# A change to a kernel

A Trainium2 kernel in raw Bass. Each change is traced through the code before it is run; then its result is given, and at the end why.

## The inputs

From the reference program:

~~~python
D_MODEL = 2048
BATCH = 1
SEQ = 512
DEPTH = 1
DEC_BATCH = 8
DEC_SEQ = 4
PAST_LEN = 2048
PAGE_SIZE = 128
MIX_WIDTH = D_MODEL
MLA_WIDTH = MIX_WIDTH // 2
CMLP_WIDTH = MIX_WIDTH - MLA_WIDTH
V_HEAD = 128
MLA_HEADS = MLA_WIDTH // V_HEAD
QK_NOPE = 128
QK_ROPE = 64
Q_RANK = 512
KV_RANK = 256
CHUNK = 128
CMLP_GW = 128
CMLP_GROUPS = CMLP_WIDTH // CMLP_GW
D_IN = Q_RANK + KV_RANK + QK_ROPE + 2 * CMLP_WIDTH
MEM_LEN = 256
MEM_HEADS = 4
MEM_HD = 128
MEM_INNER = MEM_HEADS * MEM_HD
D_FF = 4 * D_MODEL
Q_BLOCK = 128
ROPE_THETA = 10000.0
EPS = 1e-6
MLA_SCALE = (QK_NOPE + QK_ROPE) ** -0.5
kernel_name = 'hymba_mla_chunkmlp_decoder_step'
~~~

The reference program's inputs, by name, type and shape:

~~~text
x_prompt: float32 [1, 512, 2048]
x_sample: float32 [8, 4, 2048]
cache_kv_latent: float32 [1, 160, 128, 256]
cache_k_rope: float32 [1, 160, 128, 64]
cache_mem_k: float32 [1, 8, 256, 4, 128]
cache_mem_v: float32 [1, 8, 256, 4, 128]
page_table: int32 [8, 16]
mem_prompt: float32 [1, 256, 2048]
norm_mix_g: float32 [1, 2048]
w_in: float32 [1, 2048, 2880]
q_norm_g: float32 [1, 512]
w_q_up: float32 [1, 512, 1536]
kv_norm_g: float32 [1, 256]
w_uk: float32 [1, 256, 8, 128]
w_uv: float32 [1, 256, 8, 128]
v_norm_g: float32 [1, 1024]
w_spatial: float32 [1, 8, 128, 128]
b_spatial: float32 [1, 8, 128]
attn_out_g: float32 [1, 1024]
cmlp_out_g: float32 [1, 1024]
w_out: float32 [1, 2048, 2048]
norm_mem_g: float32 [1, 2048]
mem_in_g: float32 [1, 2048]
w_mem_q: float32 [1, 2048, 512]
w_mem_k: float32 [1, 2048, 512]
w_mem_v: float32 [1, 2048, 512]
w_mem_o: float32 [1, 512, 2048]
norm_ffn_g: float32 [1, 2048]
w_ffn_up: float32 [1, 2048, 8192]
w_ffn_down: float32 [1, 8192, 2048]
final_norm_g: float32 [2048]
~~~

## The kernel

This version passes the check below. Parts that the changes do not touch are left out, as marked.

~~~python
from contextlib import ExitStack
import concourse.bass as bass
from concourse import mybir
F32 = mybir.dt.float32
F32R = mybir.dt.float32r
I32 = mybir.dt.int32
ALU = mybir.AluOpType
ACT = mybir.ActivationFunctionType
AX = mybir.AxisListType.X
P = 128
D = 2048
KD = D // P
NP, NB, TS = 512, 8, 4
NS = NB * TS
TOK = NP + NS
HALF = TOK // 2
HEADS, ROPE, RT = 8, 64, 2
PAST, PAGE = 2048, 128
PAGES = PAST // PAGE
QUART = PAGES // 4
MEM, MH = 256, 4
MB = MEM // P
FFN_CHUNKS, CHUNK_TILES = 8, 8
EPS = 1e-6
MLA_SCALE = float((128 + ROPE) ** -0.5)
MEM_SCALE = float(128 ** -0.5)
PASSES = ((0, 0), (0, 1), (1, 0))
Z_Q, Z_KV, Z_PE, Z_V, Z_U, Z_TILES = 0, 4, 6, 7, 15, 23
U_IN, U_MEMK, U_MEMV = 0, 46, 54
U_QUP, U_KV, U_OUT, U_MEMQ, U_MEMO, U_FFN = 62, 68, 72, 104, 112, 120
UNITS = U_FFN + FFN_CHUNKS * 32
# ... lines 32 to 41 left out
GAINS = {}
# ... lines 43 to 48 left out
C_ID, C_ONE, C_COS, C_SIN = 0, 128, 256, 256 + TOK
C_CAUSAL = C_SIN + TOK
C_TRIL = C_CAUSAL + 128
C_BLOCK = C_TRIL + 128
C_NEW = C_BLOCK + NS
N_CONST = C_NEW + NB * NS
class Chain:
    def __init__(self, eng, sem):
        self.eng, self.sem, self.n, self.loop = eng, sem, 0, None
    def __call__(self, ins):
        ins.then_inc(self.sem, 1)
        self.n += 1
        self.eng.wait_ge(self.sem, self.n if self.loop is None else self.loop + self.n)
    def enter(self, i, per):
        self.base, self.per, self.n0 = self.n, per, self.n
        self.loop, self.n = i * per + self.base, 0
# ... lines 65 to 71 stand in the diff
        ARENA = 16512
        del arena
        at_end = [ARENA]
        def place(name, shape, dt, at):
            size = 4
            for s in shape[1:]:
                size *= s
            assert at % 32 == 0 and at + size <= 229344, (name, at, size)
            return nc.alloc_sbuf_tensor_at(name, shape, dt, offset=at)
        def fixed(name, shape, dt=F32):
            t = place(name, shape, dt, at_end[0])
            size = 4
            for s in shape[1:]:
                size *= s
            at_end[0] += (size + 31) // 32 * 32
            return t
        def sem(name):
            return ctx.enter_context(nc.semaphore(name))
        RAW = fixed("raw", [P, 4, 8, 128])
# ... lines 91 to 99 stand in the diff
        PES = fixed("k_rope_sample", [ROPE, NS])
        KNAT = fixed("latent_sample_rows", [NS, RT * 128])
        HM = fixed("head_max", [P, 4])
        HN = fixed("head_bias", [P, 4])
        HS = fixed("head_sum", [P, 4])
# ... lines 105 to 118 stand in the diff
        T = TOK * 4
        XG = place("xg", [P, 2, KD, TOK], F32R, TB)
        Z = place("z", [P, Z_TILES, TOK], F32, TB + 32 * T)
        X = place("x", [P, KD, TOK], F32, TB + 32 * T)
# ... lines 123 to 131 left out
        KVH = place("latent_split", [P, 2, RT, TOK], F32R, TB + 50176)
        PEH = place("k_rope_split", [P, 2, NP], F32R, TB + 58880)
        VT = place("v_rows", [P, 4, 1024], F32, TB)
        VTS = place("v_rows_sample", [NS, 1024], F32, TB + 16384)
        Q = place("q_heads", [P, 12, TOK], F32, TB + 60 * T)
# ... lines 137 to 143 stand in the diff
        VH = place("v_head_split", [P, 2, 4, 128], F32R, TB + 24576)
        NAT = place("page_rows", [P, PAGES, 256], F32, TB + 28672)
        PTH = []
        off = 45056
# ... lines 148 to 154 stand in the diff
        QM = place("mem_q", [P, MH, TOK], F32, TB + 48 * T)
        QMH = [place(f"mem_q_split{s}", [P, 2, NP], F32R, TB + 113152 + 4096 * s) for s in range(2)]
        PTM = place("mem_probs_t", [P, 2, MB, NP], F32R, TB + 121344)
        KMR = place("mem_k_raw", [P, MH, MEM], F32, TB + 129536)
# ... lines 159 to 161 left out
        CK = place("cache_k_sb", [P, NB, MH, MEM], F32, TB)
        CV = place("cache_v_sb", [P, NB, MB, 512], F32, TB + 32768)
# ... lines 164 to 167 left out
        PSUM = ctx.enter_context(nc.psum_tensor("psum", [P, 8, 512], F32))
        ident, ones = C[:, C_ID:C_ID + 128], C[:, C_ONE:C_ONE + 128]
        P_AT = (0, 128, 384, 768)
        ld_c, ld_g, ld_m, ld_sp, ld_uk, ld_uv, ld_x2, ld_mk, ld_ck, ld_pg = [
# ... lines 172 to 178 stand in the diff
        vch = sem("vector_steps")
        xg_hi, xg_lo = sem("split_hi"), sem("split_lo")
        sq, added, stat_sum, root, rstd = [sem(n) for n in "squared added squares_summed rooted rstd_ready".split()]
        eps_ok = sem("eps_ready")
        m_scaled, m_hi, m_lo = sem("mem_scaled"), sem("mem_hi"), sem("mem_lo")
        q_n, kv_n, pe_n, v_n = sem("q_normed"), sem("latent_normed"), sem("k_rope_ready"), sem("v_normed")
        gelu = sem("gelu_done")
        pj_hi, pj_lo = sem("proj_hi"), sem("proj_lo")
        tr, tr_out = sem("transposed"), sem("transposed_out")
# ... lines 188 to 200 stand in the diff
        msc, mnb, mex, mpn, mpt, mpth, mptl, mpv, mo = [
            sem(n) for n in ("mem_scored mem_bias_ready mem_exp mem_probs_ready mem_probs_t mem_probs_t_hi "
                             "mem_probs_t_lo mem_valued mem_head_out").split()]
        cs = sem("mem_sample_pe")
        cd = sem("mem_sample_dve")
        ca = sem("mem_sample_act")
        oh, olo = sem("mem_out_hi"), sem("mem_out_lo")
        fsq = sem("ffn_squared")
        ks_ok, half_used, sum_ok = sem("sample_latents_kept"), sem("unit_half_used"), sem("residual_squares_summed")
        h_lo = sem("ffn_hidden_lo")
# ... lines 211 to 249 stand in the diff
            sp.wait_ge(st_y, 64)
        @block.gpsimd
        def _(pool):
            pool.sem_inc(w_lo, 4)
            with pool.Fori(0, UNITS // 4) as i:
                for s in range(4):
                    pool.wait_ge(w_hi, i * 4 + (s + 1))
                    nc.gpsimd.tensor_tensor(HL[s % 2][:, 1, :, :], RAW[:, s, :, :], HL[s % 2][:, 0, :, :].bitcast(F32),
                                            ALU.subtract).then_inc(w_lo, 1)
# ... lines 259 to 264 stand in the diff
            act.dma_start(C[:, :], consts).then_inc(ld_c, 16)
            act.dma_start(MR[:, :, :], mem_t).then_inc(ld_m, 16)
            act.dma_start(PTAB[:, :], pages).then_inc(ld_pg, 16)
            act.dma_start(WT[:, :, :], w_sp_t).then_inc(ld_sp, 16)
            act.dma_start(W4[:, :, :], w_sp_4).then_inc(ld_sp, 16)
            act.dma_start(BS[:, :, :], b_sp).then_inc(ld_sp, 16)
            def hi(n):
                act.wait_ge(ld_w[n % 4], 16 * (n // 4 + 1))
                if n >= 2:
                    act.wait_ge(w_used, n - 1)
                nc.scalar.copy(HL[n % 2][:, 0, :, :], RAW[:, n % 4, :, :]).then_inc(w_hi, 1)
            def hi_loop(i, k, first, per=4):
                n = first + k
                act.wait_ge(ld_w[n % 4], (i * (per // 4) + (n // 4 + 1)) * 16)
                act.wait_ge(w_used, i * per + (n - 1))
                nc.scalar.copy(HL[n % 2][:, 0, :, :], RAW[:, n % 4, :, :]).then_inc(w_hi, 1)
            def square(name, k, src, w=TOK):
                if k == 0:
# ... lines 283 to 285 left out
                    nc.scalar.activation(ACC[:, 0:w], src, ACT.Square).then_inc(sq, 1)
# ... lines 287 to 291 left out
                nc.scalar.activation(TMP[k % 2][:, 0:w], src, ACT.Square).then_inc(sq, 1)
            def sqrt(name, dst, bank, width, w, free):
# ... lines 294 to 296 left out
                if w == TOK:
                    src = PSUM[:, bank:bank + 2, 0:HALF]
                    out = dst[:, :].rearrange("p (a n) -> p a n", a=2)
                else:
                    src, out = PSUM[:, bank, 0:w], dst[:, 0:w]
                nc.scalar.activation(out, src, ACT.Sqrt, bias=EPSC[:, 0:1], scale=1.0 / width).then_inc(root, 1)
            act.wait_ge(ld_g, 16)
            for k in range(KD):
                act.wait_ge(ld_x[k // 4], 16)
                nc.scalar.activation(XG[:, 0, k, :], X[:, k, :], ACT.Copy, scale=G[:, k:k + 1]).then_inc(xg_hi, 1)
# ... lines 307 to 358 left out
            def proj_hi(dst, src, ready, value):
                act.wait_ge(ready, value)
                nc.scalar.copy(dst, src).then_inc(pj_hi, 1)
# ... lines 362 to 369 left out
            act.dma_start(kv_t, Z[:, Z_KV:Z_KV + RT, :]).then_inc(st_out, 16)
            act.dma_start(pe_t, Z[0:ROPE, Z_PE, :]).then_inc(st_out, 16)
# ... lines 372 to 377 left out
            act.dma_start(WUK[:, :, :], w_uk_t).then_inc(ld_uk, 16)
# ... lines 379 to 393 left out
            sqrt("c", RX, 6, 1024, TOK, [(kv_n, 2)])
            for n in range(66, 72):
                hi(n)
            act.wait_ge(qabs_out, 2)
# ... lines 398 to 406 stand in the diff
                        last = nc.scalar.activation(PR[:, P_AT[qb]:P_AT[qb] + n], PSUM[:, qb, 0:n], ACT.Exp,
# ... lines 408 to 421 stand in the diff
                    act.wait_ge(pvs, NB + 1)
                nc.scalar.copy(XG[:, 0, k, :], Z[:, Z_U + k, :]).then_inc(a_hi, 1)
            act.wait_ge(uvs_out, 1)
            for k in range(8):
                square("a", k, Q[:, k, :])
            sqrt("a", RX, 6, 1024, TOK, [(c_n, 8)])
            hi(74)
            for k in range(8):
                act.wait_ge(a_n, k + 1)
                nc.scalar.copy(XG[:, 0, 8 + k, :], Q[:, k, :]).then_inc(a_hi, 1)
            act.wait_ge(a_lo, 16)
            act.dma_start(X[:, :, :], x_t).then_inc(ld_x2, 16)
# ... lines 434 to 442 left out
            def split_hi(name, first):
                for k in range(KD):
                    act.wait_ge(w_used, first)
                    act.wait_ge(t_out, {"x2": G_MEMQ, "x3": G_FFN}[name])
                    nc.scalar.activation(XG[:, 0, k, :], X[:, k, :], ACT.Copy,
                                         scale=G[:, GAINS[name] + k:GAINS[name] + k + 1]).then_inc(xg_hi, 1)
            split_hi("x2", U_MEMQ)
            act.wait_ge(ld_mk, 32)
            nc.scalar.copy(KMH[:, 0, :, :], KMR[:, :, :]).then_inc(kmh, 1)
            hi(106)
            nc.scalar.copy(VMH[:, 0, :, :], VMR[:, :, :]).then_inc(kmh, 1)
# ... lines 454 to 460 left out
            for h in range(MH):
# ... lines 462 to 464 left out
                nc.scalar.copy(QMH[h % 2][:, 0, :], QM[:, h, 0:NP]).then_inc(qmh, 1)
                act.wait_ge(mnb, h + 1)
                for qb in range(4):
                    last = nc.scalar.activation(PM[:, qb, :], PSUM[:, qb, 0:MEM], ACT.Exp, bias=HN[:, qb:qb + 1],
                                                scale=MEM_SCALE, accum_out=HS[:, qb:qb + 1])
                last.then_inc(mex, 1)
                for mb in range(MB):
                    act.wait_ge(mpt, 2 * h + mb + 1)
                    nc.scalar.copy(PTM[:, 0, mb, :], PSUM[:, 4 + mb, :]).then_inc(mpth, 1)
            act.wait_ge(cd, 3)
            nc.scalar.activation(PMS[:, 0:256], PMS[:, 0:256], ACT.Exp, scale=MEM_SCALE).then_inc(ca, 1)
            for k in range(MH):
                act.wait_ge(cd, 6)
                nc.scalar.copy(OMH[:, 0, k, :], QM[:, k, :]).then_inc(oh, 1)
# ... lines 479 to 507 left out
        def _(dve):
            step = Chain(dve, vch)
            tt, ts, stt = nc.vector.tensor_tensor, nc.vector.tensor_scalar, nc.vector.scalar_tensor_tensor
# ... lines 511 to 564 left out
            def rope(t):
# ... lines 566 to 653 left out
            for j in range(2, 12):
                q_out(j)
                if j == 5:
                    invert("c", RX)
                    for k in range(8):
                        g = GAINS["c"] + k
                        stt(Z[:, Z_U + k, :], Z[:, Z_U + k, :], G[:, g:g + 1], RX[:, :], ALU.mult, ALU.mult)\
                            .then_inc(c_n, 1)
            dve.wait_ge(t_out, G_QUP + 12)
            dve.wait_ge(st_out, 48)
            for h in range(4):
                dve.wait_ge(sc, h + 1)
                g = G_KV + h
                nc.vector.tensor_copy(KK[:, h, :], PSUM[:, 2 * (g % 2), :]).then_inc(t_out, 1)
            for j in range(2):
                rope(Q[:, 8 + j, :]).then_inc(q_ready, 1)
                dve.wait_ge(q_ready, j + 1)
            for kb in range(4):
                dve.wait_ge(sc, 5 + kb)
                g = G_KV + 4 + kb
                nc.vector.tensor_copy(VV[:, kb, 0:512], PSUM[:, 2 * (g % 2), :]).then_inc(t_out, 1)
            for j in range(2, 4):
                rope(Q[:, 8 + j, :]).then_inc(q_ready, 1)
                dve.wait_ge(q_ready, j + 1)
            for h in range(4, 8):
                dve.wait_ge(sc, 9 + h - 4)
                g = G_KV + 8 + h - 4
                nc.vector.tensor_copy(KK[:, h, :], PSUM[:, 2 * (g % 2), :]).then_inc(t_out, 1)
            for kb in range(4):
                dve.wait_ge(sc, 13 + kb)
# ... lines 684 to 690 left out
            for h in range(HEADS):
                src = Q[ROPE * (h % 2):ROPE * (h % 2) + ROPE, 8 + h // 2, NP:TOK].rearrange("p (b t) -> p b t", b=NB)
                last = nc.vector.tensor_copy(QRS[:, :, h, :], src)
            step(last)
            nc.vector.memset(PTH[3][:, 0, 0:128].bitcast(F32), 0.0)
            step(nc.vector.memset(PTH[3][:, 1, 0:128].bitcast(F32), 0.0))
            dve.wait_ge(qabs_out, 2)
            dve.wait_ge(t_out, G_KV + 16)
            def stage_qk(h, pair, hp, link):
                r = slice(ROPE * hp, ROPE * hp + ROPE)
# ... lines 701 to 781 stand in the diff
                tt(XG[:, 1, k, :], Z[:, Z_U + k, :], XG[:, 0, k, :].bitcast(F32), ALU.subtract).then_inc(a_lo, 1)
            dve.wait_ge(uvs, 1)
            nc.vector.tensor_copy(Q[:, 0:HEADS, NP:TOK], PSUM[:, 4, 0:HEADS * NS].rearrange("p (h s) -> p h s", h=HEADS))\
                .then_inc(uvs_out, 1)
            accumulate("a")
            invert("a", RX)
            for k in range(8):
                g = GAINS["a"] + k
                stt(Q[:, k, :], Q[:, k, :], G[:, g:g + 1], RX[:, :], ALU.mult, ALU.mult).then_inc(a_n, 1)
            for k in range(8):
                dve.wait_ge(a_hi, 9 + k)
                tt(XG[:, 1, 8 + k, :], Q[:, k, :], XG[:, 0, 8 + k, :].bitcast(F32), ALU.subtract).then_inc(a_lo, 1)
            def residual_loop(first_g, done, units_per_pair, trips, tiles=2):
                with dve.Fori(0, trips) as i:
                    step.enter(i, 2 * tiles)
                    for k in range(tiles):
# ... lines 798 to 801 left out
                        tt(x2, x2, banks(g), ALU.add).then_inc(t_out, 1)
# ... lines 803 to 812 left out
            dve.sem_inc(sum_ok, 1)
            split_lo("x2", 16)
            dve.wait_ge(kmh, 1)
            tt(KMH[:, 1, :, :], KMR[:, :, :], KMH[:, 0, :, :].bitcast(F32), ALU.subtract).then_inc(kml, 1)
            dve.wait_ge(kmh, 2)
            tt(VMH[:, 1, :, :], VMR[:, :, :], VMH[:, 0, :, :].bitcast(F32), ALU.subtract).then_inc(kml, 1)
            invert("x2", RX)
            for h in range(MH):
                g = G_MEMQ + h
                dve.wait_ge(w_used, U_MEMQ + 2 * h + 2)
                tt(two(QM[:, h, :]), banks(g), two(RX[:, :]), ALU.mult).then_inc(t_out, 1)
            for h in range(MH):
# ... lines 825 to 829 left out
                ts(HN[:, :], HM[:, :], -MEM_SCALE, None, ALU.mult).then_inc(mnb, 1)
# ... lines 831 to 846 left out
            ts(MDG[:, 0:128], ident, MQ[:, 0:1], None, ALU.mult).then_inc(cd, 1)
# ... lines 848 to 853 left out
            tt(MXM[:, 256:384], PMS[:, 0:128], PMS[:, 128:256], ALU.add).then_inc(cd, 1)
# ... lines 855 to 860 left out
            nc.vector.tensor_copy(QM[:, :, NP:TOK].rearrange("p h (b t) -> p h b t", b=NB),
                                  PSUM[:, 5, 0:128].rearrange("p (b h t) -> p h b t", b=NB, h=MH)).then_inc(cd, 1)
            for k in range(MH):
                dve.wait_ge(oh, k + 1)
                tt(OMH[:, 1, k, :], QM[:, k, :], OMH[:, 0, k, :].bitcast(F32), ALU.subtract).then_inc(olo, 1)
            step(nc.vector.memset(ACC[:, :], 0.0))
            residual_loop(G_MEMO, ((half_used, 7), (w_used, U_MEMO + 1)), 1, 8)
            dve.sem_inc(sum_ok, 1)
            split_lo("x3", 32)
            invert("x3", RX)
            with dve.Fori(0, FFN_CHUNKS) as c:
                with dve.Fori(0, CHUNK_TILES // 2) as p:
                    for t in range(2):
# ... lines 874 to 877 left out
                        stt(two(TMP[0][:, :]), banks(g), 0.0, two(RX[:, :]), ALU.max, ALU.mult).then_inc(t_out, 1)
# ... lines 879 to 881 left out
                        ts(hh, hs, 1.0, None, ALU.mult).then_inc(h_lo, 1)
                        dve.wait_ge(h_lo, j * 2 + 1)
                        tt(H[:, 1, bass.ds(p * 2 + t, 1), :], hs, hh.bitcast(F32), ALU.subtract).then_inc(h_lo, 1)
                with dve.Fori(0, 4) as p:
                    for t in range(4):
                        g = G_FFN + CHUNK_TILES + t
                        xs = X[:, bass.ds(p * 4 + t, 1), :].rearrange("p a (b n) -> p (a b) n", b=2)
                        dve.wait_ge(w_used, c * 32 + p * 4 + (U_FFN + 16 + t + 1))
                        tt(xs, xs, banks(g), ALU.add).then_inc(t_out, 1)
            accumulate("x4")
            invert("x4", RX)
            for k in range(KD):
                g = GAINS["x4"] + k
                stt(X[:, k, :], X[:, k, :], G[:, g:g + 1], RX[:, :], ALU.mult, ALU.mult).then_inc(y_ok, 1)
# ... lines 896 to 904 stand in the diff
                    for half in range(2):
                        last = mm(PSUM[:, s + half, 0:HALF], HL[slot][:, wp, blk, :],
                                  src[:, xp, k, HALF * half:HALF * (half + 1)],
                                  start=start and n == 0, stop=stop and n == 2)
                return last
            def wide_tile(g, n, i=None, per=0, tiles=0, ready=None):
# ... lines 911 to 914 left out
                for half in range(2):
                    pe.wait_ge(w_lo, n + half + 5 if i is None else i * per + (n + half + 5))
# ... lines 917 to 946 left out
            def mem_k(h):
                g = G_MEMK + h
                pe.wait_ge(t_out, g - 1)
                for half in range(2):
                    n = U_MEMK + 2 * h + half
                    pe.wait_ge(w_lo, n + 5)
# ... lines 953 to 1015 left out
            for j in range(12):
                g, n = G_QUP + j, U_QUP + j // 2
                pe.wait_ge(t_out, g - 1)
                if j % 2 == 0:
                    pe.wait_ge(w_lo, n + 5)
# ... lines 1021 to 1027 left out
            for group in range(2):
                n = U_KV + 2 * group
                pe.wait_ge(w_lo, n + 5)
                for h in range(4):
# ... lines 1032 to 1037 left out
                    last.then_inc(sc, 1)
                pe.wait_ge(sc, 8 * group + 4)
                pe.sem_inc(w_used, 1)
                pe.wait_ge(w_lo, n + 6)
                for kb in range(4):
                    g = G_KV + 8 * group + 4 + kb
                    pe.wait_ge(t_out, g - 1)
                    for k in range(RT):
                        for n3, (wp, xp) in enumerate(PASSES):
                            last = mm(PSUM[:, 2 * (g % 2), :], KVH[:, xp, k, 128 * kb:128 * kb + 128],
                                      HL[(n + 1) % 2][:, wp, 4 * k:4 * k + 4, :],
                                      start=k == 0 and n3 == 0, stop=k == RT - 1 and n3 == 2)
                    last.then_inc(sc, 1)
                pe.wait_ge(sc, 8 * group + 8)
                pe.sem_inc(w_used, 1)
            pe.wait_ge(ld_uk, 16)
            pe.wait_ge(t_out, G_KV)
            for r in range(RT):
                for h in range(HEADS):
                    last = mm(PSUM[:, 4 + r, NS * h:NS * h + NS], WUK[:, h, 128 * r:128 * r + 128], Q[:, h, NP:TOK],
                              start=True, stop=True)
# ... lines 1059 to 1114 stand in the diff
                        for n3, (vp, pp) in enumerate(PASSES):
# ... lines 1116 to 1125 stand in the diff
                for r in range(RT):
                    last = mm(PSUM[:, 4, NS * h:NS * h + NS], WUV[:, r, 128 * h:128 * h + 128], OL[:, r, h, :],
                              start=r == 0, stop=r == RT - 1)
            last.then_inc(uvs, 1)
            pe.wait_ge(h_out, HEADS + 1)
            sum_squares("a", 6)
            wide_tile(G_OUT, U_OUT, ready=(a_lo, 0))
            wide_tile(G_OUT + 1, U_OUT + 2)
# ... lines 1134 to 1178 left out
            nc.tensor.transpose(PSUM[:, 4, 0:128], MXM[:, 0:128], ident).then_inc(cs, 1)
            pe.wait_ge(cd, 2)
            mm(PSUM[:, 4, 128:256], ones, MDG[:, 0:128], start=True, stop=True).then_inc(cs, 1)
            pe.wait_ge(cd, 4)
            mm(PSUM[:, 4, 256:384], ones, MXM[:, 256:384], start=True, stop=True).then_inc(cs, 1)
# ... lines 1184 to 1228 left out
def kernel(x_prompt, x_sample, cache_kv_latent, cache_k_rope, cache_mem_k, cache_mem_v, page_table, mem_prompt,
# ... lines 1230 to 1265 left out
    w_stream = np.concatenate(stream, 0)
# ... lines 1267 to 1270 left out
    gains = np.concatenate([a(g).reshape(-1, P) for g in (norm_mix_g, q_norm_g, kv_norm_g, v_norm_g, attn_out_g,
                                                          cmlp_out_g, norm_mem_g, mem_in_g, norm_ffn_g,
                                                          final_norm_g)], 0).T
    consts = np.zeros((P, N_CONST), np.float32)
    consts[:, C_ID:C_ID + 128] = np.eye(P)
    consts[:, C_ONE:C_ONE + 128] = 1.0
    half = ROPE // 2
    pos = np.concatenate([np.arange(NP), np.tile(PAST + np.arange(TS), NB)]).astype(np.float32)
    inv = np.float32(10000.0) ** (-np.arange(half, dtype=np.float32) / np.float32(half))
    ang = pos[None, :] * inv.astype(np.float32)[:, None]
    cos, sin = np.cos(ang).astype(np.float32), np.sin(ang).astype(np.float32)
    consts[:, C_COS:C_COS + TOK] = np.concatenate([cos] * 4, 0)
    consts[:, C_SIN:C_SIN + TOK] = np.concatenate([-sin, sin, -sin, sin], 0)
    r = np.arange(P)
    consts[:, C_CAUSAL:C_CAUSAL + 128] = np.where(r[None, :] <= r[:, None], 0.0, -3e38)
# ... lines 1286 to 1295 stand in the diff
    wsp = a(w_spatial)[0]
    ins = {
        "w_stream": w_stream,
        "x_t": columns(x_all),
        "mem_t": columns(a(mem_prompt)[0]),
        "gains": gains,
        "consts": consts,
        "w_sp_t": wsp.transpose(2, 0, 1),
        "w_sp_4": np.tile(wsp[:, :TS, :TS].transpose(2, 0, 1), (NB, 1, NB)),
# ... lines 1305 to 1312 stand in the diff
        "mem_v_p": a(cache_mem_v)[0].reshape(NB, MB, P, MH * P).transpose(2, 0, 1, 3),
    }
    nc = bacc.Bacc("TRN2", target_bir_lowering=False, num_devices=1)
    arrays, args = {}, []
    for name, v in ins.items():
        v = np.ascontiguousarray(v)
        arrays[f"in_{name}"] = v
        args.append(nc.dram_tensor(f"in_{name}", v.shape, mybir.dt.from_np(v.dtype), kind="ExternalInput").ap())
    for i, shape in enumerate(_OUTS):
# ... lines 1322 to 1325 left out
    def rows(t):
# ... lines 1327 to 1334 left out
~~~

## The check

Each version is built for the chip and then run in the instruction-level simulator with its race detector on. The run must end, and the outputs must be finite and agree with the reference within bounds. A version can fail by a data race, a semaphore race, a deadlock, NaN or inf, wrong values, a read of memory that it has not written, or a refusal by the build. The simulator fills memory that was never written with NaN and refuses most reads of bytes that still belong to an earlier tile. The race detector takes semaphore waits and drains, with what follows from them, as order. Queue order serves between TensorE's matmuls and transposes, except in the row-tile case below; on another engine it does not order a compute instruction's write after an earlier compute instruction's read, whatever the distance. It also counts as data races, when nothing orders them, two engines on one PSUM bank and 32-partition quadrant, reads included; two matmuls from different row tiles of one tiling mode into one bank and quadrant; and two Pool instructions in which different Q7 cores both read or both write the same 16 partitions, the cores being counted from each operand's start partition. A wait on an engine's compute instruction covers its earlier compute instructions. Most reads of SBUF or PSUM bytes last written under another tensor's name are refused, padding included.

## Change 1, to the kernel above

~~~diff
--- before.py
+++ after.py
@@ -65,7 +65,7 @@
     def leave(self, trips):
         assert self.n == self.per, (self.n, self.per)
         self.loop, self.n = None, self.base + trips * self.per
-def trunk(nc, w_stream, x_t, mem_t, gains, consts, w_sp_t, w_sp_4, b_sp, w_uk_t, w_uv_p, pool_t, rope_t, pool_n,
+def trunk(nc, w_stream, x_t, mem_t, gains, consts, w_sp_t, w_sp_4, b_sp, w_uk_t, w_uv_p, pool_t, pool_n,
           pages, mem_k_t, mem_v_p, y_t, kv_t, pe_t, mk_t, mv_p, cv_t):
     with ExitStack() as ctx:
         arena = ctx.enter_context(nc.sbuf_tensor("arena", [P, 53200], F32))
@@ -91,9 +91,12 @@
         HL = [fixed(f"hl{s}", [P, 2, 8, 128], F32R) for s in range(2)]
         C = fixed("consts_sb", [P, N_CONST])
         G = fixed("gains_sb", [P, N_GAINS])
+        S_AT = at_end[0]
         RX = fixed("rstd_x", [P, TOK])
         TMP = [fixed(f"square{s}", [P, TOK]) for s in range(2)]
         ACC = fixed("square_sum", [P, TOK])
+        S = place("sample_scores", [NS, PAST + NS], F32, S_AT)
+        assert S_AT + (PAST + NS) * 4 <= at_end[0]
         QAS = fixed("q_abs_sample", [P, RT, NB, HEADS, TS])
         QRS = fixed("q_rope_sample", [ROPE, NB, HEADS, TS])
         KS = fixed("latent_sample", [P, RT, NS])
@@ -105,14 +108,13 @@
         HR = fixed("head_rsum", [P, 4])
         QA = fixed("q_abs_batch", [P, RT, NS])
         QR = fixed("q_rope_batch", [ROPE, NS])
-        MX = fixed("sample_max", [P, NS])
-        MQ = fixed("sample_max_col", [P, 1])
-        DG = fixed("sample_max_diag", [NS, NS])
-        MBC = fixed("sample_max_row", [P, NS])
-        SN = fixed("new_scores", [NS, NS])
-        PN = fixed("new_probs", [NS, NS])
-        SS = fixed("sample_sum", [P, NS])
-        RS = fixed("sample_rsum", [P, NS])
+        SMX = fixed("sample_quarter_max", [NS, 8])
+        SM = fixed("sample_max", [NS, 1])
+        SB = fixed("sample_bias", [NS, 1])
+        SS = fixed("sample_sum", [NS, 1])
+        SR = fixed("sample_rsum", [NS, 1])
+        PNT = fixed("new_probs_t", [NS, NS])
+        MQ = fixed("mem_sample_max_col", [P, 1])
         EPSC = fixed("eps", [P, 1])
         PTAB = fixed("page_ids", [1, NB * PAGES], I32)
         TB = at_end[0]
@@ -137,7 +139,8 @@
         KK = place("k_heads", [P, HEADS, NP], F32, TB + 63552)
         VV = place("v_heads", [P, 4, 1024], F32, TB + 79936)
         PR = place("probs", [P, 1280], F32, TB + 96320)
-        KT = place("page_cols", [P, 2, QUART, 384], F32, TB)
+        KT = [place(f"page_cols{q}", [P, QUART, 384], F32, at)
+              for q, at in enumerate((TB, TB + 6144, ARENA, ARENA + 6144))]
         QH = place("q_head_split", [P, 2, NP], F32R, TB + 12288)
         QRH = place("q_rope_head_split", [P, 2, NP], F32R, TB + 16384)
         KH = place("k_head_split", [P, 2, NP], F32R, TB + 20480)
@@ -148,7 +151,8 @@
         for kb, w in enumerate((512, 384, 256, 256)):
             PTH.append(place(f"probs_t{kb}", [P, 2, w], F32R, TB + off))
             off += 8 * w
-        PS = place("sample_probs", [P, PAGES, NS], F32, TB + 56320)
+        PST = place("sample_probs_t", [P, PAGES, NS], F32, TB + 56320)
+        SO = place("sample_latent_rows", [NS, RT * 128], F32, ARENA + 12288)
         WUK = place("w_uk_sb", [P, HEADS, 256], F32, TB + 55 * T)
         WUV = place("w_uv_sb", [P, RT, 1024], F32, TB + 55 * T)
         OL = place("latent_out_sample", [P, RT, HEADS, NS], F32, TB + 55 * T + 8192)
@@ -172,7 +176,7 @@
             sem(f"loaded_{n}") for n in "consts gains mem spatial w_uk w_uv x_again mem_kv mem_cache page_ids".split()]
         ld_x = [sem(f"loaded_x{c}") for c in range(4)]
         ld_w = [sem(f"loaded_unit_slot{s}") for s in range(4)]
-        ld_kt = [sem(f"loaded_page_cols{s}") for s in range(2)]
+        ld_kt = [sem(f"loaded_page_cols{q}") for q in range(4)]
         ld_nat = sem("loaded_page_rows")
         w_hi, w_lo, w_used = sem("unit_hi"), sem("unit_lo"), sem("unit_used")
         t_out = sem("tile_evacuated")
@@ -188,13 +192,14 @@
         mix, mix_out, mask_ok = sem("mixed"), sem("mixed_out"), sem("spatial_masked")
         q_ready, qabs, qabs_out = sem("q_ready"), sem("q_abs_done"), sem("q_abs_out")
         c_n = sem("c_normed")
-        stg, sc, nb, ex, pn = [sem(n) for n in
-                               "head_staged head_scored head_bias_ready head_exp head_probs_ready".split()]
+        stg_qk, stg_v, sc, nb, ex, pn = [
+            sem(n) for n in ("head_qk_staged head_v_staged head_scored head_bias_ready head_exp "
+                             "head_probs_ready").split()]
         pt, pt_hi, pt_lo, pv, h_out = [sem(n) for n in "probs_t probs_t_hi probs_t_lo head_valued head_out".split()]
-        qst, sn, kt_used, smx, mxt, dg, bc, ssub, sex, ssum, pvs, ol = [
-            sem(n) for n in ("sample_q_staged sample_scored page_cols_used sample_max_ready sample_max_t "
-                             "sample_diag sample_max_bc sample_shifted sample_exp sample_sum_ready sample_valued "
-                             "sample_out").split()]
+        qst, kt_used, s_max, s_out, sn, s_bias, sex, s_t, pst, pvs, s_rows, s_cols, ol = [
+            sem(n) for n in ("sample_q_staged quarter_scored quarter_max quarter_out new_keys_scored "
+                             "sample_bias_ready sample_exp sample_probs_transposed sample_probs_t_ready sample_valued "
+                             "sample_rows_ready sample_cols_done sample_out").split()]
         uvs, uvs_out = sem("sample_heads_done"), sem("sample_heads_out")
         a_n, a_hi, a_lo = sem("a_normed"), sem("merge_hi"), sem("merge_lo")
         kmh, kml, qmh, qml = sem("mem_kv_hi"), sem("mem_kv_lo"), sem("mem_q_hi"), sem("mem_q_lo")
@@ -211,39 +216,44 @@
         y_ok = sem("y_ready")
         st_out, st_y, st_mk = sem("stored_small"), sem("stored_y"), sem("stored_mem_kv")
         block = ctx.enter_context(nc.Block())
-        FIRST_UNITS = U_OUT + 4
         @block.sync
         def _(sp):
+            def load_unit(n, s, after):
+                sp.wait_ge(w_lo, after)
+                sp.dma_start(RAW[:, s, :, :], w_stream[bass.ds(n, 1), :, :, :].rearrange("a p b n -> (a p) b n"))\
+                    .then_inc(ld_w[s], 16)
             def load_units(first, n):
                 with sp.Fori(0, n // 4) as i:
                     for s in range(4):
-                        sp.wait_ge(w_lo, i * 4 + (first + s - 4 + 1 + 4))
-                        sp.dma_start(RAW[:, s, :, :], w_stream[bass.ds(i * 4 + (first + s), 1), :, :, :]
-                                     .rearrange("a p b n -> (a p) b n")).then_inc(ld_w[s], 16)
-            load_units(0, FIRST_UNITS)
+                        load_unit(i * 4 + (first + s), s, i * 4 + (first + s + 1))
+            load_units(0, U_OUT)
+            for s in range(2):
+                load_unit(U_OUT + s, s, U_OUT + s + 1)
             sp.wait_ge(ld_pg, 16)
             sp.wait_ge(w_used, U_KV)
+            sp.wait_ge(w_lo, U_OUT + 2 + 4)
             def page_ids(b, first):
                 return [sp.value_load(PTAB[0:1, bass.ds(b * PAGES + first + g, 1)], min_val=0,
                                       max_val=pool_n.shape[0] - 1) for g in range(QUART)]
             with sp.Fori(0, NB) as b:
                 for q in range(4):
-                    if q == 2:
-                        for first in range(0, PAGES, QUART):
-                            ids = page_ids(b, first)
-                            if first == 0:
-                                sp.wait_ge(pvs, b + 1)
-                            for g, pid in enumerate(ids):
-                                sp.dma_start(NAT[:, first + g, :], pool_n[bass.ds(pid, 1), :, :]
-                                             .rearrange("a p n -> (a p) n")).then_inc(ld_nat, 16)
                     ids = page_ids(b, q * QUART)
                     sp.wait_ge(kt_used, b * 4 + (q + 1))
                     for g, pid in enumerate(ids):
-                        sp.dma_start(KT[:, q % 2, g, 0:256], pool_t[bass.ds(pid, 1), :, :]
-                                     .rearrange("a p n -> (a p) n")).then_inc(ld_kt[q % 2], 16)
-                        sp.dma_start(KT[0:ROPE, q % 2, g, 256:384], rope_t[bass.ds(pid, 1), :, :]
-                                     .rearrange("a p n -> (a p) n")).then_inc(ld_kt[q % 2], 16)
-            load_units(FIRST_UNITS, UNITS - FIRST_UNITS)
+                        sp.dma_start(KT[q][:, g, :], pool_t[bass.ds(pid, 1), :, :].rearrange("a p n -> (a p) n"))\
+                            .then_inc(ld_kt[q], 16)
+                for first in range(0, PAGES, QUART):
+                    ids = page_ids(b, first)
+                    if first == 0:
+                        sp.wait_ge(pvs, b + 1)
+                    for g, pid in enumerate(ids):
+                        sp.dma_start(NAT[:, first + g, :], pool_n[bass.ds(pid, 1), :, :]
+                                     .rearrange("a p n -> (a p) n")).then_inc(ld_nat, 16)
+            sp.wait_ge(kt_used, 4 * NB + 4)
+            load_unit(U_OUT + 2, 2, U_OUT + 3)
+            sp.wait_ge(s_cols, NB)
+            load_unit(U_OUT + 3, 3, U_OUT + 4)
+            load_units(U_OUT + 4, UNITS - U_OUT - 4)
             for c in range(4):
                 sp.wait_ge(y_ok, 4 * c + 4)
                 sp.dma_start(y_t[:, 4 * c:4 * c + 4, :], X[:, 4 * c:4 * c + 4, :]).then_inc(st_y, 16)
@@ -259,6 +269,7 @@
         @block.scalar
         def _(act):
             act.sem_inc(fsq, 1)
+            act.sem_inc(pst, 1)
             act.dma_start(G[:, :], gains).then_inc(ld_g, 16)
             for c in range(4):
                 act.dma_start(X[:, 4 * c:4 * c + 4, :], x_t[:, 4 * c:4 * c + 4, :]).then_inc(ld_x[c], 16)
@@ -398,9 +409,14 @@
             act.dma_start(WUV[:, :, :], w_uv_p).then_inc(ld_uv, 16)
             hi(72)
             hi(73)
+            act.wait_ge(c_n, 8)
             with act.Fori(0, HEADS // 2) as i:
                 for hp in range(2):
                     h = i * 2 + hp
+                    def quarter_out(q):
+                        act.wait_ge(kt_used, h * 4 + (q + 5))
+                        nc.scalar.copy(S[:, 512 * q:512 * q + 512], PSUM[0:NS, 4 + q % 2, :]).then_inc(s_out, 1)
+                    quarter_out(0)
                     act.wait_ge(nb, h + 1)
                     for qb in range(4):
                         n = (qb + 1) * 128
@@ -408,14 +424,20 @@
                                                     bias=HN[:, qb:qb + 1], scale=MLA_SCALE,
                                                     accum_out=HS[:, qb:qb + 1])
                     last.then_inc(ex, 1)
+                    for q in range(1, 4):
+                        quarter_out(q)
+                    act.wait_ge(s_bias, h + 1)
+                    act.wait_ge(s_out, h * 4 + 4)
+                    nc.scalar.activation(S[:, :], S[:, :], ACT.Exp, bias=SB[:, :], scale=MLA_SCALE,
+                                         accum_out=SS[:, :]).then_inc(sex, 1)
                     for kb in range(4):
                         w = NP - 128 * kb
                         act.wait_ge(pt, h * 4 + (kb + 1))
                         lo = 0 if kb < 3 else 128
                         nc.scalar.copy(PTH[kb][:, 0, lo:lo + w], PSUM[:, kb, 128 * kb:NP]).then_inc(pt_hi, 1)
-                    act.wait_ge(ssub, h + 1)
-                    nc.scalar.activation(PS[:, :, :], PS[:, :, :], ACT.Exp, scale=MLA_SCALE).then_inc(sex, 1)
-                    nc.scalar.activation(PN[:, :], PN[:, :], ACT.Exp, scale=MLA_SCALE).then_inc(sex, 1)
+                    act.wait_ge(s_t, h + 1)
+                    nc.scalar.copy(PST[:, :, :], PSUM[:, 4, :].rearrange("p (g q) -> p g q", g=PAGES))
+                    nc.scalar.copy(PNT[:, :], PSUM[0:NS, 5, 0:NS]).then_inc(pst, 1)
             for k in range(8):
                 if k == 0:
                     act.wait_ge(c_n, 8)
@@ -701,81 +723,80 @@
                 sq_, sr = Q[:, bass.ds(h, 1), 0:NP], Q[r, bass.ds(pair + 8, 1), 0:NP]
                 sk = KK[:, bass.ds(h, 1), :]
                 for dst, src in ((QH[:, 0:1, :], sq_), (QRH[r, 0:1, :], sr), (KH[:, 0:1, :], sk)):
-                    link(ts(dst, src, 1.0, None, ALU.mult))
+                    last = ts(dst, src, 1.0, None, ALU.mult)
+                link(last)
                 for dst, hi_part, src in ((QH[:, 1:2, :], QH[:, 0:1, :], sq_), (QRH[r, 1:2, :], QRH[r, 0:1, :], sr),
                                           (KH[:, 1:2, :], KH[:, 0:1, :], sk)):
-                    link(tt(dst, src, hi_part.bitcast(F32), ALU.subtract))
+                    last = tt(dst, src, hi_part.bitcast(F32), ALU.subtract)
+                last.then_inc(stg_qk, 1)
             def stage_v(h, link):
                 src = VV[:, :, bass.ds(h * 128, 128)]
                 link(ts(VH[:, 0, :, :], src, 1.0, None, ALU.mult))
                 return tt(VH[:, 1, :, :], src, VH[:, 0, :, :].bitcast(F32), ALU.subtract)
+            def stage_sample(b):
+                ts(QA[:, :, :], QAS[:, :, bass.ds(b, 1), :, :].rearrange("p r a h t -> p r (a h t)"), 1.0, None,
+                   ALU.mult)
+                ts(QR[:, :], QRS[:, bass.ds(b, 1), :, :].rearrange("p a h t -> p (a h t)"), 1.0, None,
+                   ALU.mult).then_inc(qst, 1)
             stage_qk(0, 0, 0, step)
-            stage_v(0, step).then_inc(stg, 1)
+            stage_sample(0)
+            stage_v(0, step).then_inc(stg_v, 1)
             causal = C[:, C_CAUSAL:C_CAUSAL + 128]
-            def sample_out(b):
-                dve.wait_ge(pvs, b + 2)
-                step(nc.vector.reciprocal(RS[:, :], PSUM[:, 7, 0:NS]))
-                for r in range(RT):
-                    last = tt(OL[:, r, :, bass.ds(b * TS, TS)],
-                              PSUM[:, 7, 64 + 32 * r:96 + 32 * r].rearrange("p (h t) -> p h t", h=HEADS),
-                              RS[:, :].rearrange("p (h t) -> p h t", h=HEADS), ALU.mult)
-                last.then_inc(ol, 1)
-            PER = 44
+            PER = 18
             with dve.Fori(0, HEADS // 2) as i:
                 step.enter(i, PER)
                 for hp in range(2):
                     h = i * 2 + hp
-                    dve.wait_ge(sn, h + 1)
-                    ts(QA[:, :, :], QAS[:, :, bass.ds(h, 1), :, :].rearrange("p r a h t -> p r (a h t)"), 1.0, None,
-                       ALU.mult)
-                    ts(QR[:, :], QRS[:, bass.ds(h, 1), :, :].rearrange("p a h t -> p (a h t)"), 1.0, None,
-                       ALU.mult).then_inc(qst, 1)
+                    nxt, pair = (h + 1, i) if hp == 0 else ((h + 1) % HEADS, (i + 1) % (HEADS // 2))
+                    def quarter_max(q):
+                        dve.wait_ge(s_out, h * 4 + (q + 1))
+                        nc.vector.reduce_max(SMX[:, q:q + 1], S[:, 512 * q:512 * q + 512], AX).then_inc(s_max, 1)
                     dve.wait_ge(sc, h + 17)
                     for qb in range(4):
                         d = PSUM[:, qb, 128 * qb:128 * qb + 128]
-                        step(tt(d, d, causal, ALU.add))
+                        last = tt(d, d, causal, ALU.add)
+                    step(last)
                     for qb in range(4):
-                        step(nc.vector.reduce_max(HM[:, qb:qb + 1], PSUM[:, qb, 0:128 * (qb + 1)], AX))
+                        last = nc.vector.reduce_max(HM[:, qb:qb + 1], PSUM[:, qb, 0:128 * (qb + 1)], AX)
+                    step(last)
                     ts(HN[:, :], HM[:, :], -MLA_SCALE, None, ALU.mult).then_inc(nb, 1)
-                    nxt, pair = (h + 1, i) if hp == 0 else ((h + 1) % HEADS, (i + 1) % (HEADS // 2))
+                    quarter_max(0)
                     stage_qk(nxt, pair, 1 - hp, step)
-                    if hp == 1:
-                        sample_out(i * 2)
-                    dve.wait_ge(sn, h + 2)
-                    step(nc.vector.tensor_reduce(MX[:, :], PSUM[:, 4, :].rearrange("p (g q) -> p q g", g=PAGES), AX,
-                                                 ALU.max))
-                    step(tt(SN[:, :], PSUM[0:NS, 5, 0:NS],
-                            C[0:NS, bass.ds(h * NS + C_NEW, NS)], ALU.add))
-                    tt(MX[0:NS, :], MX[0:NS, :], SN[:, :], ALU.max).then_inc(smx, 1)
+                    quarter_max(1)
                     dve.wait_ge(ex, h + 1)
                     step(nc.vector.reciprocal(HR[:, :], HS[:, :]))
                     for qb in range(4):
                         p_ = PR[:, P_AT[qb]:P_AT[qb] + 128 * (qb + 1)]
                         last = ts(p_, p_, HR[:, qb:qb + 1], None, ALU.mult)
                     last.then_inc(pn, 1)
-                    dve.wait_ge(mxt, h + 1)
-                    step(nc.vector.reduce_max(MQ[0:NS, :], PSUM[0:NS, 5, 128:256], AX))
-                    ts(DG[:, :], C[0:NS, C_ID:C_ID + NS], MQ[0:NS, 0:1], None, ALU.mult).then_inc(dg, 1)
+                    quarter_max(2)
+                    quarter_max(3)
+                    dve.wait_ge(sn, h + 1)
+                    step(tt(S[:, PAST:PAST + NS], PSUM[0:NS, 7, 256:256 + NS], C[0:NS, bass.ds(h * NS + C_NEW, NS)],
+                            ALU.add))
+                    dve.wait_ge(s_max, h * 4 + 4)
+                    step(nc.vector.reduce_max(SMX[:, 4:5], S[:, PAST:PAST + NS], AX))
+                    step(nc.vector.reduce_max(SM[:, :], SMX[:, 0:5], AX))
+                    ts(SB[:, :], SM[:, :], -MLA_SCALE, None, ALU.mult).then_inc(s_bias, 1)
+                    stage_sample(nxt)
                     for kb in range(4):
                         dve.wait_ge(pt_hi, h * 4 + (kb + 1))
                         lo = 0 if kb < 3 else 128
                         w = NP - 128 * kb
                         tt(PTH[kb][:, 1, lo:lo + w], PSUM[:, kb, 128 * kb:NP],
                            PTH[kb][:, 0, lo:lo + w].bitcast(F32), ALU.subtract).then_inc(pt_lo, 1)
-                    dve.wait_ge(bc, h + 1)
-                    step(nc.vector.tensor_copy(MBC[:, :], PSUM[:, 5, 256:288]))
-                    dve.wait_ge(pvs, h + 1)
-                    tt(PS[:, :, :], PSUM[:, 4, :].rearrange("p (g q) -> p g q", g=PAGES),
-                       MBC[:, :].rearrange("p (a q) -> p a q", a=1).to_broadcast([P, PAGES, NS]), ALU.subtract)
-                    tt(PN[:, :], SN[:, :], MBC[0:NS, :], ALU.subtract).then_inc(ssub, 1)
                     dve.wait_ge(pv, h + 1)
                     ts(Q[:, bass.ds(h, 1), 0:NP], PSUM[:, 6:7, :], 1.0, None, ALU.mult).then_inc(h_out, 1)
-                    stage_v(nxt, step).then_inc(stg, 1)
-                    dve.wait_ge(sex, h * 2 + 2)
-                    step(nc.vector.tensor_reduce(SS[:, :], PS[:, :, :].rearrange("p g q -> p q g"), AX, ALU.add))
-                    tt(SS[0:NS, :], SS[0:NS, :], PN[:, :], ALU.add).then_inc(ssum, 1)
-                    if hp == 1:
-                        sample_out(i * 2 + 1)
+                    stage_v(nxt, step).then_inc(stg_v, 1)
+                    dve.wait_ge(pvs, h + 2)
+                    step(nc.vector.reciprocal(SR[:, :], SS[:, :]))
+                    ts(SO[:, :], PSUM[0:NS, 7, 0:256], SR[:, :], None, ALU.mult).then_inc(s_rows, 1)
+                    dve.wait_ge(s_cols, h + 1)
+                    for r in range(RT):
+                        last = ts(OL[:, r, :, bass.ds(h * TS, TS)],
+                                  PSUM[:, 7, 320 + 32 * r:352 + 32 * r].rearrange("p (h t) -> p h t", h=HEADS),
+                                  1.0, None, ALU.mult)
+                    last.then_inc(ol, 1)
                 step.leave(HEADS // 2)
             for k in range(8):
                 dve.wait_ge(a_hi, k + 1)
@@ -896,9 +917,8 @@
         @block.tensor
         def _(pe):
             mm = nc.tensor.matmul
-            pe.sem_inc(kt_used, 2)
+            pe.sem_inc(kt_used, 4)
             pe.sem_inc(pvs, 1)
-            pe.sem_inc(sn, 1)
             def tile_block(g, slot, blk, src, k, start, stop):
                 s = 2 * (g % 2)
                 for n, (wp, xp) in enumerate(PASSES):
@@ -1059,56 +1079,49 @@
                 last.then_inc(qabs, 1)
             pe.wait_ge(qabs_out, 2)
             pe.wait_ge(t_out, G_KV + 16)
-            def sample_values(b):
-                pe.wait_ge(sex, b * 2 + 2)
-                pe.wait_ge(ssum, b + 1)
-                pe.wait_ge(ol, b + 1)
-                mm(PSUM[:, 7, 0:NS], ones, SS[:, :], start=True, stop=True)
-                pe.wait_ge(ld_nat, (b + 1) * (16 * PAGES))
-                for r in range(RT):
-                    dst = PSUM[:, 7, 64 + 32 * r:96 + 32 * r]
-                    for g in range(PAGES):
-                        mm(dst, NAT[:, g, 128 * r:128 * r + 128], PS[:, g, :], start=g == 0, stop=False)
-                    last = mm(dst, KNAT[:, 128 * r:128 * r + 128], PN[:, :], start=False, stop=True)
-                last.then_inc(pvs, 1)
+            def head_scores(hp, h1):
+                rows = slice(ROPE * hp, ROPE * hp + ROPE)
+                pe.wait_ge(stg_qk, h1)
+                for qb in range(4):
+                    w = max(256, 128 * (qb + 1))
+                    for n3, (qp, kp) in enumerate(PASSES):
+                        mm(PSUM[:, qb, 0:w], QH[:, qp, 128 * qb:128 * qb + 128], KH[:, kp, 0:w], start=n3 == 0,
+                           stop=False)
+                    for n3, (qp, kp) in enumerate(PASSES):
+                        last = mm(PSUM[:, qb, 0:w], QRH[rows, qp, 128 * qb:128 * qb + 128], PEH[rows, kp, 0:w],
+                                  start=False, stop=n3 == 2)
+                last.then_inc(sc, 1)
+            head_scores(0, 1)
             with pe.Fori(0, HEADS // 2) as i:
                 for hp in range(2):
                     h = i * 2 + hp
-                    rows = slice(ROPE * hp, ROPE * hp + ROPE)
-                    pe.wait_ge(stg, h + 1)
-                    pe.wait_ge(pt_lo, h * 4 + 1)
-                    for qb in range(4):
-                        w = max(256, 128 * (qb + 1))
-                        for n3, (qp, kp) in enumerate(PASSES):
-                            mm(PSUM[:, qb, 0:w], QH[:, qp, 128 * qb:128 * qb + 128], KH[:, kp, 0:w], start=n3 == 0,
-                               stop=False)
-                        for n3, (qp, kp) in enumerate(PASSES):
-                            last = mm(PSUM[:, qb, 0:w], QRH[rows, qp, 128 * qb:128 * qb + 128], PEH[rows, kp, 0:w],
-                                      start=False, stop=n3 == 2)
-                    last.then_inc(sc, 1)
-                    if hp == 1:
-                        sample_values(i * 2)
                     pe.wait_ge(qst, h + 1)
+                    pe.wait_ge(pst, h + 1)
                     for q in range(4):
-                        pe.wait_ge(ld_kt[q % 2], (h * 2 + (q // 2 + 1)) * (2 * 16 * QUART))
-                        for g in range(QUART):
-                            dst = PSUM[:, 4, NS * (QUART * q + g):NS * (QUART * q + g) + NS]
-                            for r in range(RT):
-                                mm(dst, KT[:, q % 2, g, 128 * r:128 * r + 128], QA[:, r, :], start=r == 0, stop=False)
-                            last = mm(dst, KT[0:ROPE, q % 2, g, 256:384], QR[:, :], start=False, stop=True)
-                        last.then_inc(kt_used, 1)
+                        pe.wait_ge(ld_kt[q], (h + 1) * (16 * QUART))
+                        if q >= 2:
+                            pe.wait_ge(s_out, h * 4 + (q - 1))
+                        dst = PSUM[0:NS, 4 + q % 2, :]
+                        for r in range(RT):
+                            mm(dst, QA[:, r, :], KT[q][:, :, 128 * r:128 * r + 128], start=r == 0, stop=False)
+                        mm(dst, QR[:, :], KT[q][0:ROPE, :, 256:384], start=False, stop=True).then_inc(kt_used, 1)
+                    pe.wait_ge(ol, h + 1)
                     for r in range(RT):
-                        mm(PSUM[0:NS, 5, 0:NS], KS[:, r, :], QA[:, r, :], start=r == 0, stop=False)
-                    mm(PSUM[0:NS, 5, 0:NS], PES[:, :], QR[:, :], start=False, stop=True).then_inc(sn, 1)
+                        mm(PSUM[0:NS, 7, 256:256 + NS], QA[:, r, :], KS[:, r, :], start=r == 0, stop=False)
+                    mm(PSUM[0:NS, 7, 256:256 + NS], QR[:, :], PES[:, :], start=False, stop=True).then_inc(sn, 1)
                     pe.wait_ge(pn, h + 1)
                     for kb in range(4):
                         for qb in range(kb, 4):
                             last = nc.tensor.transpose(PSUM[:, kb, 128 * qb:128 * qb + 128],
                                                        PR[:, P_AT[qb] + 128 * kb:P_AT[qb] + 128 * kb + 128], ident)
                         last.then_inc(pt, 1)
-                    pe.wait_ge(smx, h + 1)
-                    nc.tensor.transpose(PSUM[0:NS, 5, 128:256], MX[:, :], ident).then_inc(mxt, 1)
+                    pe.wait_ge(sex, h + 1)
+                    for g in range(PAGES):
+                        nc.tensor.transpose(PSUM[:, 4, NS * g:NS * g + NS], S[:, 128 * g:128 * g + 128],
+                                            ident[0:NS, 0:NS])
+                    nc.tensor.transpose(PSUM[0:NS, 5, 0:NS], S[:, PAST:PAST + NS], ident[0:NS, 0:NS]).then_inc(s_t, 1)
                     pe.wait_ge(h_out, h + 1)
+                    pe.wait_ge(stg_v, h + 1)
                     for kb in range(4):
                         pe.wait_ge(pt_lo, h * 4 + (kb + 2))
                         q0 = min(128 * kb, 256)
@@ -1116,10 +1129,17 @@
                             last = mm(PSUM[:, 6, q0:NP], VH[:, vp, kb, :], PTH[kb][:, pp, :],
                                       start=kb == 0 and n3 == 0, stop=kb == 3 and n3 == 2)
                     last.then_inc(pv, 1)
-                    pe.wait_ge(dg, h + 1)
-                    mm(PSUM[:, 5, 256:288], ones[0:NS, :], DG[:, :], start=True, stop=True).then_inc(bc, 1)
-                    if hp == 1:
-                        sample_values(i * 2 + 1)
+                    pe.wait_ge(pst, h + 2)
+                    pe.wait_ge(ld_nat, (h + 1) * (16 * PAGES))
+                    for g in range(PAGES):
+                        mm(PSUM[0:NS, 7, 0:256], PST[:, g, :], NAT[:, g, :], start=g == 0, stop=False)
+                    mm(PSUM[0:NS, 7, 0:256], PNT[:, :], KNAT[:, :], start=False, stop=True).then_inc(pvs, 1)
+                    head_scores(1 - hp, h + 2)
+                    pe.wait_ge(s_rows, h + 1)
+                    for r in range(RT):
+                        last = nc.tensor.transpose(PSUM[:, 7, 320 + 32 * r:352 + 32 * r],
+                                                   SO[:, 128 * r:128 * r + 128], ident[0:NS, 0:NS])
+                    last.then_inc(s_cols, 1)
             pe.wait_ge(ld_uv, 16)
             pe.wait_ge(ol, NB + 1)
             for h in range(HEADS):
@@ -1286,10 +1306,10 @@
     consts[:, C_TRIL:C_TRIL + 128] = r[:, None] <= r[None, :]
     s = np.arange(NS)
     consts[:NS, C_BLOCK:C_BLOCK + NS] = (s[:, None] // TS == s[None, :] // TS) & (s[:, None] % TS <= s[None, :] % TS)
-    new = np.full((NS, NB, HEADS, TS), -3e38, np.float32)
+    new = np.full((HEADS, TS, NB, NS), -3e38, np.float32)
     for b in range(NB):
         for k in range(TS):
-            new[b * TS + k, b, :, k:] = 0.0
+            new[:, k:, b, b * TS + k] = 0.0
     consts[:NS, C_NEW:C_NEW + NB * NS] = new.reshape(NS, -1)
     lat, rope = a(cache_kv_latent)[0], a(cache_k_rope)[0]
     n_pool = lat.shape[0]
@@ -1305,8 +1325,8 @@
         "b_sp": np.broadcast_to(a(b_spatial)[0][None], (P, 8, P)),
         "w_uk_t": uk.transpose(2, 1, 0),
         "w_uv_p": uv.reshape(RT, P, HEADS * P).transpose(1, 0, 2),
-        "pool_t": lat.reshape(n_pool, PAGE, RT, P).transpose(0, 3, 2, 1).reshape(n_pool, P, RT * PAGE),
-        "rope_t": rope.transpose(0, 2, 1),
+        "pool_t": np.concatenate([lat.reshape(n_pool, PAGE, RT, P).transpose(0, 3, 2, 1).reshape(n_pool, P, -1),
+                                  np.concatenate([rope.transpose(0, 2, 1)] * 2, 1)], 2),
         "pool_n": lat,
         "pages": a(page_table).astype(np.int32).reshape(1, -1),
         "mem_k_t": a(cache_mem_k)[0].transpose(3, 0, 2, 1),
~~~

### Trace

1. Hunks in order.
   - `trunk` loses `rope_t`.
   - `S` (8320 B) is laid over `RX`, `TMP`, `ACC`.
   - The old sample tiles go; `SMX`, `SM`, `SB`, `SS`, `SR`, `PNT`, `MQ` come.
   - `KT` becomes four tiles, at TB, TB+6144, ARENA, ARENA+6144. `PST` replaces `PS`, and `SO` sits at ARENA+12288.
   - `ld_kt` grows to four semaphores; `stg` splits into `stg_qk` and `stg_v`; sample semaphores are renamed.
   - SP loads units 72 and 73, then the pages, then 74, 75 and the rest.
   - ACT copies score quarters from banks 4 and 5, exponentiates `S`, and evacuates `PST` and `PNT`.
   - DVE stages the next head and takes the row maxima.
   - PE puts sample queries on PSUM rows, and `head_scores` runs one head ahead.
   - The host reorders `new` and joins rope to `pool_t`.

2. Space and names. `RX`, two `TMP` and `ACC` are 4 × 2176 = 8704 B, above 8320. The fixed area shrinks, so TB does not rise. `S` columns 0:2048 are written by the quarter copies and 2048:2080 by DVE before the exponential reads them. ACT's `act.wait_ge(c_n, 8)` comes before the first copy and follows the last printed use of `RX`. Closed for `RX`.

3. Does `KT` in the RAW area meet weights? `RAW` slots are 4096 B. `KT[2]` and `KT[3]` cover bytes 0 to 12288 (slots 0, 1, 2), and `SO` starts slot 3. `sp.wait_ge(w_lo, U_OUT + 2 + 4)` is 78; with the initial 4 that means 74 units are split, 0 to 73. Unit 74 returns to slot 2 after `kt_used` 36 = 4 + 32. Unit 75 returns to slot 3 after `s_cols` 8. `SO`'s DVE write follows `pvs`, which follows `ld_nat`, which SP issued after w_lo 78. The order holds.

4. Page counts. At b=0 `kt_used` is 4 and the waits are 1 to 4. At b=3, q=2 the wait is 15 = 4 + 8 + 3, the previous trip's use of that tile. At b=7, q=3 it is 32. ACT's `h*4 + (q + 5)` is 4 + 4h + q + 1, exactly that quarter. `ld_kt[q]` gains 64 per trip, matching `(h + 1) * (16 * QUART)`. No mismatch.

5. Chain count. Per head the `step` calls are causal, maxima, `stage_qk`, `HR`, the new scores, `SMX[:, 4:5]`, `SM`, `stage_v`, `SR`: 9. Two heads give `PER = 18`. Agrees.

6. Banks 4 and 5. Quarter 2 rewrites bank 4 after `s_out` 4h+1, quarter 3 rewrites bank 5 after 4h+2. The transposes follow `sex`, which follows all four copies. The next head's quarter 0 waits `pst` h+1, whose increment sits on the `PNT` copy and covers the earlier `PST` copy. Clear.

7. Bank 7. The new-key matmul waits `ol` h+1. The first trip needs an initial increment of `ol` that is not in the printed lines; the old `pe.wait_ge(ol, b + 1)` before the first output and the final `NB + 1` fit one. DVE reads the new scores after `sn`. PE writes values only after `pst` h+2, which follows `s_t`, `sex`, `s_bias` and so that read. The transposes at 320 follow `s_rows`. No two engines overlap there.

8. Banks 0 to 3 and the removed `pt_lo` wait. `head_scores` for h+1 now follows the value matmuls, which waited up to `pt_lo` 4h+5, so every evacuation read is done. `stage_qk(nxt)` rewrites `QH` after `sc` h+17, the last read of head h. `stage_v(nxt)` rewrites `VH` after `pv`. These hold inside the loop.

9. Can the loop lock? PE's `pn` needs DVE after `ex`; `ex` needs ACT after quarter 0 and `nb`; `nb` needs `sc`, issued one trip earlier. Quarters 2 and 3 need only ACT copies that lie after `ex`. `s_bias` needs `sn`, issued before `pn`. `sex`, then `s_t`, then `pst` follow in turn. SP loads b's rows before b+1's columns. No cycle appears.

10. The last trip, h=7. `head_scores(1 - hp, h + 2)` is called with hp=1, so it is `head_scores(0, 9)`. DVE's `stg_qk` reaches 1 + 8 = 9, so it runs, a surplus pass reading `QH`, `QRH`, `KH`. In PE order it comes after `.then_inc(pvs, 1)` of h=7. What protects those reads from the next user of the bytes?

11. The next user is ACT after its loop: `act.wait_ge(c_n, 8)`, `act.wait_ge(pvs, NB + 1)`, then `nc.scalar.copy(XG[:, 0, k, :], Z[:, Z_U + k, :])`. `pvs` starts at 1 and reaches 9 with trip 7's value matmul, before the surplus scores. ACT's last wait inside the loop is `s_t` 8, earlier still on PE. Neither covers `head_scores(0, 9)`.

12. Addresses. `XG[:, 0, k, :]` is at TB + 2176k. For k=5 it spans TB+10880 to TB+13056; `QH` begins at TB+12288. k=6 covers TB+13056 to 15232. k=7 covers TB+15232 to 17408, crossing into `QRH` at TB+16384. The surplus matmuls read `QH[:, qp, ...]` on all 128 partitions and `QRH` on rows 0 to 63. The Trainium skill's overview says the engines are independent and meet only through semaphores, so ACT's write and PE's read are unordered. In the old order the last scores preceded the last `pvs`, so that same wait protected them.

13. Does another path order ACT behind PE? `s_cols` 8 goes to DVE and SP; ACT waits on neither before the copies. `a_lo` and `uvs_out` waits come after these eight copies. `stg_qk` 9 orders DVE before PE only. The pair stays open.

14. Remaining places. `new` reshapes to rows (head, step) and columns (b, key), matching the slice at `h * NS + C_NEW`. `pool_t` is [n, 128, 384], matching `KT[q][:, g, :]`. The 32-row transposes use a 32 by 32 identity. Nothing there fails.

15. Weighing. The loop body is well ordered; the fault is the surplus ninth `head_scores`, read after the semaphore that releases its operands to ACT. The order is missing on every schedule, so the detector is expected to report SBUF bytes of `QH` or `QRH` against `XG`. If ACT's write lands first, PE's read could instead be the access reported.

Verdict before the run: it fails with a data race (chance of passing: 5 in 100).

### Result

The version failed with a data race.

~~~text
RaceCondition: Single-core race (core 0)
WRITE(xg_79) without proper synchronization with prior op READ(q_head_split_103) which is PE instruction #3765, but this WRITE is only synchronized with PE instructions through #3763.
Prior Instruction I-5304 :  PE Matmult out=[dt.float32@psum_set:[[4096, 128], [1, 256]]] in=[dt.float32r@k_head_split_105_set+512:[[1024, 128], [1, 256]], dt.float32r@q_head_split_103_set:[[1024, 128], [1, 128]]] start_tensor_calc=False stop_tensor_calc=False tile_size=(128, 128) tile_position=(0, 0) 
Current Instruction I-1355 : ACT TensorCopy out=[dt.float32r@xg_79_set+2720:[[17408, 128], [1, 544]]] in=[dt.float32@z_80_set+10880:[[12512, 128], [1, 544]]]  update:S[merge_hi]++1
~~~

## Trying a fix

Steps 10 to 13 found this fault: the message's write is ACT's copy k=5 (offset 2720 words, Z at 10880) and its read is a `QH` matmul of the surplus `head_scores(0, 9)`, past the instruction that `pvs` 9 covers. ACT needs a later count from PE; `s_cols` 8 follows that pass.

~~~diff
--- before.py
+++ after.py
@@ -442,5 +442,5 @@
                 if k == 0:
                     act.wait_ge(c_n, 8)
-                    act.wait_ge(pvs, NB + 1)
+                    act.wait_ge(s_cols, NB)
                 nc.scalar.copy(XG[:, 0, k, :], Z[:, Z_U + k, :]).then_inc(a_hi, 1)
             act.wait_ge(uvs_out, 1)
~~~

`s_cols` gains 1 per head and starts at 0, so NB = 8 arrives with the last transposes, behind the surplus scores and the last value matmuls in PE's queue. The old `pvs` order is therefore kept. PE needs only `s_rows` 8 from DVE there, and DVE needs no later ACT step, so no cycle arises. `s_rows` also puts the surplus staging writes before ACT. The remaining risk is a later fault that this report hid. Chance of passing: 86 in 100.

The patched version passed the check.

The pass confirms that waiting on `s_cols` 8 closes the race, and the check reported no second fault behind it; the patched version was not run on a chip. The patch cures it. It gives up overlap of copies k=0 to 4, which miss `QH`, with the surplus pass, and that pass stays. Besides the `s_rows` 8 that the forecast names for the transposes, the surplus pass before them waits for `stg_qk` 9, which DVE issues earlier.

## Why change 1 failed

The deciding rule is the check's: a wait on an engine's compute instruction covers that instruction and its earlier compute instructions, not later ones on that engine. The Trainium skill's overview likewise requires semaphores between engines. Before the change, trip 7's scores preceded its `pvs` increment, so ACT's loop-exit wait covered them. On a chip the disturbed matmuls would give a ninth score set that no printed line consumes, so the printed code shows no damaged output; not run.

The trace in hindsight. Steps 10 to 12 decided it, and they hold.

Step 6 is loose in "The next head's quarter 0 waits `pst` h+1": that holds only if h there is the next head. With the h of the step's other counts, the wait is h+2, the value that the current head's `PNT` copy brings (1 initial, plus h+1).

Step 9 is false in "Quarters 2 and 3 need only ACT copies that lie after `ex`": quarter 2 waits `s_out` 4h+1, the `quarter_out(0)` copy, which lies before `ex`; of the two, only quarter 3's copy lies after. There is still no cycle.

Step 2 is false as worded in "follows the last printed use of `RX`": the wait follows the last printed use before the loop, and printed lines such as `invert("a", RX)` use it again after. Step 7 rests on an unprinted initial `ol` increment. The message settles step 13's open pair.

To carry over. When a loop is pipelined so that the next trip's work is issued after the semaphore that releases shared buffers, check the last trip's surplus pass. The wait at loop exit must cover that pass's last read of the operand bytes, directly or through a chain of waits, before those bytes are written again.
